# A change to a kernel

A Trainium2 kernel in raw Bass. Each change is traced through the code before it is run; then its result is given, and at the end why.

## The inputs

From the reference program:

~~~python
D_MODEL = 1024
BATCH = 1
SEQ = 512
DEPTH = 1
DEC_BATCH = 1
DEC_SEQ = 32
PAST_LEN = 1024
CHUNK = 64
N_META = 16
CONV_CH = 512
CONV_WIDTH = 31
SB_HEADS = 8
SB_HEAD_DIM = 64
SB_WIDTH = SB_HEADS * SB_HEAD_DIM
MIX_WIDTH = CONV_CH + SB_WIDTH
IN_WIDTH = 2 * CONV_CH + 3 * SB_WIDTH
Q_BLOCK = 128
N_GROUPS = 4
EXPERTS_PER_GROUP = 8
N_EXPERTS = N_GROUPS * EXPERTS_PER_GROUP
TOP_K = 2
D_EXPERT = 256
EPS = 1e-6
kernel_name = 'hymba_conformer_stickbreak_hmoe_stream'
_drawn_inputs = setup_inputs
def setup_inputs(seed: int = 0) -> dict:
    key = jax.random.key(seed)
    ks = jax.random.split(key, 24)
    f32 = jnp.float32
    nrm = lambda k, shape, s: jax.random.normal(k, shape, f32) * s
    return {
        'x_prompt': nrm(ks[0], (BATCH, SEQ, D_MODEL), 1.0),
        'x_sample': nrm(ks[1], (DEC_BATCH, DEC_SEQ, D_MODEL), 1.0),
        'cache_k': nrm(ks[2], (DEPTH, DEC_BATCH, PAST_LEN, SB_HEADS, SB_HEAD_DIM), 1.0),
        'cache_v': nrm(ks[3], (DEPTH, DEC_BATCH, PAST_LEN, SB_HEADS, SB_HEAD_DIM), 1.0),
        'cache_conv': nrm(ks[4], (DEPTH, DEC_BATCH, CONV_WIDTH - 1, CONV_CH), 0.5),
        'meta_tokens': nrm(ks[5], (N_META, D_MODEL), 1.0),
        'g_mix': 1.0 + nrm(ks[6], (DEPTH, D_MODEL), 0.02),
        'w_in': nrm(ks[7], (DEPTH, D_MODEL, IN_WIDTH), D_MODEL ** -0.5),
        'conv_w': nrm(ks[8], (DEPTH, CONV_WIDTH, CONV_CH), CONV_WIDTH ** -0.5),
        'conv_b': nrm(ks[9], (DEPTH, CONV_CH), 0.02),
        'conv_ln_g': 1.0 + nrm(ks[10], (DEPTH, CONV_CH), 0.02),
        'conv_ln_b': nrm(ks[11], (DEPTH, CONV_CH), 0.02),
        'g_sb': 1.0 + nrm(ks[12], (DEPTH, SB_WIDTH), 0.02),
        'w_out': nrm(ks[13], (DEPTH, MIX_WIDTH, D_MODEL), MIX_WIDTH ** -0.5),
        'g_ffn': 1.0 + nrm(ks[14], (DEPTH, D_MODEL), 0.02),
        'w_router_group': nrm(ks[15], (DEPTH, D_MODEL, N_GROUPS), D_MODEL ** -0.5),
        'b_router_group': nrm(ks[16], (DEPTH, N_GROUPS), 0.01),
        'w_router_expert': nrm(ks[17], (DEPTH, D_MODEL, N_EXPERTS), D_MODEL ** -0.5),
        'b_router_expert': nrm(ks[18], (DEPTH, N_EXPERTS), 0.01),
        'w_expert_in': nrm(ks[19], (DEPTH, N_EXPERTS, D_MODEL, 2 * D_EXPERT), D_MODEL ** -0.5),
        'w_expert_out': nrm(ks[20], (DEPTH, N_EXPERTS, D_EXPERT, D_MODEL), D_EXPERT ** -0.5),
        'g_final': 1.0 + nrm(ks[21], (D_MODEL,), 0.02),
    }
def setup_inputs(seed=0):
    import zlib
    import numpy as np
    out = dict(_drawn_inputs(seed))
    spreads = {}
    factors = {'conv_ln_b': 3.663,
     'g_ffn': 2.726,
     'b_router_group': 8.0,
     'b_router_expert': 4.091,
     'g_final': 2.749}
    for name, (base, spread) in spreads.items():
        noise = np.random.default_rng([zlib.crc32(name.encode()), seed]).standard_normal(out[name].shape)
        drawn = base * np.exp(spread * noise) if base else spread * noise
        out[name] = __import__('jax').numpy.asarray(drawn.astype(out[name].dtype))
    for name, factor in factors.items():
        out[name] = (out[name] * factor).astype(out[name].dtype)
    return out
~~~

## The kernel

This version passes the check below. Parts that the changes do not touch are left out, as marked.

~~~python
from contextlib import ExitStack
import concourse.bass as bass
from concourse import mybir
ALU = mybir.AluOpType
ACT = mybir.ActivationFunctionType
AX = mybir.AxisListType
F32 = mybir.dt.float32
F32R = mybir.dt.float32r
BF16 = mybir.dt.bfloat16
I32 = mybir.dt.int32
U32 = mybir.dt.uint32
P = 128
# ... lines 13 to 15 left out
NI = CC // P
HEADS, HD = 8, 64
META, SEQ, TS, PAST = 16, 512, 32, 1024
TP = META + SEQ
S0 = TP + 16
COLS = S0 + TS
# ... lines 22 to 24 left out
ROWS = [P, P, P, P, COLS - 4 * P]
NC = len(ROWS)
TAPS = 31
HIST = TAPS - 1
UW = HIST + TP + HIST + TS
US = HIST + TP
EPS = 1e-6
NEG = -1.0e30
NG, EPG, NE, FE = 4, 8, 32, 256
TILE = 64
NTILE = COLS // TILE
BIGF = 65536.0
PAIRS = NE // 2
RING = 3
WI_SLOTS, WO_SLOTS, ROW_BUFS = 7, 7, 1
HALVED = 2
TAPS_EARLY = (10, 13, 13, 9, 9, 9, 9, 9, 13)
# ... lines 42 to 49 stand in the diff
WARM = 12
HSLOTS = 3
MORE_TURNED, MORE_XT, MORE_GU, MORE_SIL, MORE_ACT, MORE_ACT_TURNED, MORE_ACT_T, MORE_ROWS, MORE_SCALED = range(1, 10)
MORE = MORE_SCALED
def build(nc, x_prompt, x_sample, cache_k, cache_v, cache_conv, meta, g_mix, w_in, conv_w, conv_b,
          ln_g, ln_b, g_sb, w_out, g_ffn, w_rg, b_rg, w_re, b_re, w_ei, w_eo, g_fin,
          y_p, y_s, nk_p, nv_p, ncv_p, nk_s, nv_s, ncv_s):
    with ExitStack() as ctx:
        def sb(name, shape, dt=F32):
            return ctx.enter_context(nc.sbuf_tensor(name, shape, dt))
        def sem(name):
            return ctx.enter_context(nc.semaphore(name))
        ps = ctx.enter_context(nc.psum_tensor("ps", [P, 8, 512], F32))
        x = sb("x", [P, NC, D])
        def sb_rounded(name, cols):
            with nc.sbuf_tensor(name, [P, cols], F32R) as t:
                return t
# ... lines 67 to 72 left out
        lowf = low[:, :]
        ht = lowf[:, 0:4608].rearrange("p (k t) -> p k t", k=KD)
        qk = lowf[:, 4608:9216].rearrange("p (k t) -> p k t", k=KD)
        vflat = lowf[:, 9216:11776]
        v = vflat.rearrange("p (c n) -> p c n", c=NC)
        uflat = lowf[:, 11776:14256]
        u = uflat.rearrange("p (i t) -> p i t", i=NI)
        ident = sb("ident", [P, P])
        negs = sb("negs", [P, 2 * P])
        nones = negs[:, P:2 * P]
        identb = sb("identb", [P, P], BF16)
        later = sb("later", [P, P], BF16)
        tril = sb("tril", [P, P], BF16)
        onesb = sb("onesb", [P, P], BF16)
        vt = sb("vt", [P, 24])
        cwt = sb("cwt", [P, NI, TAPS])
        stat = sb("stat", [P, 48])
# ... lines 90 to 96 stand in the diff
        qt = qk[:, 0:NI, :]
        kt = qk[:, NI:2 * NI, :]
        h2t = [lowf[:, 4608 + 1024 * b:5632 + 1024 * b].rearrange("p (k t) -> p k t", k=KD) for b in range(2)]
        ckt = cw[:, 0:4096].rearrange("p (i s) -> p i s", i=NI)
        cv = cw[:, 4096:8192].rearrange("p (b c) -> p b c", b=8)
        wout = cw[:, :].rearrange("p (k n) -> p k n", k=8)
        def part(lo, n):
            return big[:, lo:lo + n]
        win = [part(s * 1024, 1024).rearrange("p (k n) -> p k n", k=KD) for s in range(WSLOTS)]
        wv = part(6144, 4096).rearrange("p (k n) -> p k n", k=KD)
        wv_lo = low_r[:, 4608:8704].rearrange("p (k n) -> p k n", k=KD)
        wv_hi = big_r[:, 10240:14336].rearrange("p (k n) -> p k n", k=KD)
        ckraw = part(10240, 4096).rearrange("p (b c) -> p b c", b=8)
        CW = UW - HIST
        conv = part(14336, 4 * CW).rearrange("p (i t) -> p i t", i=NI)
        yc = part(16704, NI * COLS).rearrange("p (i t) -> p i t", i=NI)
        ht_hi = cw_r[:, 0:4608].rearrange("p (k t) -> p k t", k=KD)
# ... lines 114 to 127 left out
        def two(lo):
            return part(lo, 1024).rearrange("p (a t) -> p a t", a=2)
        wts = [two(3072 + 1024 * b) for b in range(4)]
# ... lines 131 to 134 left out
        ko.append(ko[0][:, 0:1, :])
# ... lines 136 to 171 left out
        def late(lo, n):
            return cw[:, 2048 + lo:2048 + lo + n]
        def early(lo, n):
            return rest[:, 1672 + lo:1672 + lo + n]
# ... lines 176 to 178 left out
        pick.append(early(0, 64).rearrange("p (k e) -> p k e", k=2))
# ... lines 180 to 188 left out
        at = early(263, 2 * NC).rearrange("p (c k) -> p c k", c=NC)
# ... lines 190 to 193 left out
        iotile = cwt[:, :, :].rearrange("p i j -> p (i j)")[:, 0:TILE]
        ecol = cwt[:, :, :].rearrange("p i j -> p (i j)")[:, TILE:TILE + NE]
# ... lines 196 to 232 left out
        pool_chain = sem("pool_chain")
        dve_chain = sem("dve_chain")
# ... lines 235 to 264 left out
        product_ready = sem("product_ready")
        pool_tap_done = sem("pool_tap_done")
# ... lines 267 to 269 left out
        beta_ready = sem("beta_ready")
# ... lines 271 to 273 left out
        wtt_ready = sem("wtt_ready")
        av_done = sem("av_done")
# ... lines 276 to 322 left out
        scattered = [sem(f"scattered{b}") for b in range(ROW_BUFS)]
        more_free = sem("more_free")
        more_loaded = sem("more_loaded")
        more_idx = sem("more_idx")
        more_gathered = sem("more_gathered")
        more_chain = sem("more_chain")
        more_scattered = sem("more_scattered")
        experts_done = sem("experts_done")
        y_cleared = sem("y_cleared")
        y_loaded = [sem(f"y_loaded{c}") for c in range(NC)]
        gfn_loaded = sem("gfn_loaded")
        sum_ready = sem("sum_ready")
        ssq3_ready = sem("ssq3_ready")
        yo_ready = sem("yo_ready")
        yo_stored = sem("yo_stored")
        N_CONST = 14
        EARLY_CONST = 9
# ... lines 340 to 350 stand in the diff
        steps = [st for st in order if "n" in st]
        NS = len(steps)
        for s, st in enumerate(steps):
            st["s"] = s
        for q, st in enumerate(order):
            st["q"], st["bank"] = q, 2 * ((NQ - 1 - q) % 2)
        for g, sts in enumerate(groups):
            for n, st in enumerate(sts):
                st.update(g=g, first=n == 0, last=n == len(sts) - 1)
        group_end = [sts[-1]["q"] for sts in groups]
        O_BANK = (6, 7, 6, 7, 6)
        def step_at(q):
            return order[q] if 0 <= q < NQ and "n" in order[q] else None
        def group_at(q):
            return group_end.index(q) if q in group_end else None
        def mixed(c):
            return CHUNK_OF.index(c) + 1
        OUT_BANK = (4, 2, 6, 2, 6)
        MEAN_BANK, LN_BANK = 2, 0
        def tap_order():
            left, last, units = [TAPS] * NI, None, NI
            turns = [n for i in range(NI) for n in [i + 1] * TAPS_EARLY[i]]
            for n in range(NI * TAPS):
                units = turns[n] if n < len(turns) else NI
                others = [i for i in range(units) if left[i] and i != last]
                last = max(others, key=lambda i: left[i]) if others else last
                yield last, TAPS - left[last]
                left[last] -= 1
        taps = list(tap_order())
        taps_by_dve = sum(TAPS_EARLY) + STEP_TAPS
        product_of = lambda n: part(592 * (n % 4), CW)
# ... lines 382 to 387 left out
        def each_further_tile(eng, tile, before=lambda: None):
# ... lines 389 to 392 left out
                n = eng.alloc_register("tiles")
# ... lines 394 to 402 left out
        def _(sp):
# ... lines 404 to 406 left out
            for r, g in enumerate((g_mix, conv_b, ln_g, ln_b, g_sb)):
                lo = 0 if r == 0 else 8 + 4 * (r - 1)
                k = 8 if r == 0 else 4
                sp.dma_start(vecrow[lo:lo + k, :], g[0].rearrange("(k n) -> k n", k=k)).then_inc(vec_loaded, 16)
            w3 = w_in[0].rearrange("(k p) n -> p k n", p=P)
            def load_x(c):
                lo = P * c - META
                sp.dma_start(x[:, c, :], xp[lo:lo + P]).then_inc(x_loaded[c], 16)
# ... lines 415 to 423 left out
            sp.dma_start(convrow[0:TAPS, :], conv_w[0]).then_inc(convw_loaded, 16)
# ... lines 425 to 430 left out
            for j, lo in enumerate(starts):
                if j >= WSLOTS:
                    sp.wait_ge(proj_done, j - WSLOTS + 1)
                sp.dma_start(win[j % WSLOTS], w3[:, :, lo:lo + P]).then_inc(win_loaded[j % WSLOTS], 16)
                if j >= 16 - 9:
                    r = j - (16 - 9)
                    sp.wait_ge(pool_chain, 1)
# ... lines 438 to 460 left out
            sp.wait_ge(av_done, groups[1][-1]["s"] + 1)
# ... lines 462 to 464 left out
            def load_router():
                sp.wait_ge(av_done, NS)
# ... lines 467 to 544 left out
            def more(n, e, t):
# ... lines 546 to 551 left out
            each_further_tile(sp, more)
# ... lines 553 to 555 left out
            for c in range(NC):
                for k, dst in enumerate((y0[c], y1[c])):
                    lo = k * COLS + P * c
                    sp.dma_start(dst[0:ROWS[c], :], y_dram[lo:lo + ROWS[c], :]).then_inc(y_loaded[c], 16)
# ... lines 560 to 570 left out
        def _(pool):
            done = [0]
            def const(ins):
                done[0] += 1
                ins.then_inc(const_ready, 1)
# ... lines 576 to 586 left out
            const(pool.memset(yc[:, :, TP:S0], 0.0))
# ... lines 588 to 592 left out
            select(identb[:, :], ALU.is_equal, 1)
            select(later[:, :], ALU.is_ge, -1)
            select(tril[:, :], ALU.is_gt, -1)
            assert done[0] == N_CONST
            roots = [0]
            def root(t):
                roots[0] += 1
                pool.wait_ge(var_ready, roots[0])
                pool.tensor_tensor(t, t, nhalf[0:t.shape[0], :].broadcast_to(list(t.shape)), ALU.pow).then_inc(rstd_ready, 1)
            for c in range(NC):
                root(stat[0:ROWS[c], 24 + c:25 + c])
            pool.wait_ge(v_done, NC)
            pool.memset(zrows, 0.0).then_inc(pool_chain, 1)
            def tap(n):
                i, j = taps[n]
                last = tap_before[n]
                if last < taps_by_dve:
# ... lines 610 to 617 stand in the diff
                pool.tensor_tensor(yc[:, i, 0:TP], t[:, 0:TP], conv[:, i, 0:TP], ALU.add).then_inc(yc_ready, 1)
                pool.tensor_tensor(yc[:, i, S0:COLS], t[:, US:US + TS], conv[:, i, US:US + TS], ALU.add).then_inc(pool_tap_done, 1)
            def head_root(g):
                t = stat_o if g == 1 else stat_h
                roots[0] += 1
                pool.wait_ge(var_ready, roots[0])
                pool.tensor_scalar(t, t, EPS, None, ALU.add).then_inc(head_mean_ready, 1)
                pool.wait_ge(head_mean_ready, g + 1)
                pool.tensor_tensor(t, t, nhalf[:, :].broadcast_to(list(t.shape)), ALU.pow).then_inc(rstd_ready, 1)
            marks = [taps_by_dve]
            for n in POOL_TAPS:
                marks.append(marks[-1] + n)
            marks.append(NI * TAPS)
            for g in range(3):
                for n in range(marks[g], marks[g + 1]):
                    tap(n)
                head_root(g)
# ... lines 635 to 655 left out
            for c in range(NC):
# ... lines 657 to 659 left out
                root(stat[0:ROWS[c], 32 + c:33 + c])
# ... lines 661 to 691 left out
            def more(n, e, t):
# ... lines 693 to 710 left out
            def table():
                for b in range(ROW_BUFS):
                    pool.wait_ge(scattered[b], 16 * len(range(b, PAIRS - 1, ROW_BUFS)))
                pool.memset(fill, BIGF).then_inc(pool_chain, 1)
                pool.wait_ge(pool_chain, 2)
# ... lines 716 to 726 left out
            each_further_tile(pool, more, table)
            pool.sem_inc(experts_done, 1)
            for c in range(NC):
                root(stat[0:ROWS[c], 40 + c:41 + c])
        @block.tensor
        def _(pe):
# ... lines 733 to 744 left out
            def values(c, between):
# ... lines 746 to 757 left out
                elif c < NC - 1:
                    pe.wait_ge(ht_hi_ready, ROUNDED_AT[c])
                    for m, (h, wts) in enumerate(((ht_hi, wv_hi), (ht_hi, wv_lo), (ht_lo, wv_hi))):
# ... lines 761 to 764 left out
                        for k in range(KD):
                            if c == 1 and m < 2 and k % 2 == 0:
                                pe.wait_ge((w_hi_ready, w_lo_ready)[m], k // 2 + 1)
                            mm = pe.matmul(ps[:, 4 + c % 2, :], h[:, k, cols], wts[:, k, :],
# ... lines 769 to 787 left out
            for i in range(NI):
                mm = pe.transpose(ps[:, 7, 31 * i:31 * i + 31], convrow[0:TAPS, P * i:P * i + P], ident[0:TAPS, 0:TAPS])
# ... lines 790 to 795 left out
            def product(j, half, k, w, h, first, last):
                cols = slice(PROJ * half, PROJ * half + PROJ)
                return pe.matmul(ps[:, proj_bank(j) + half, 0:PROJ], w[:, k, :], h[:, k, cols], start=first, stop=last,
# ... lines 799 to 850 left out
            def scores(st):
                bank_free(st["q"])
                bank, n = st["bank"], st["n"]
                if "qb" in st:
                    i, q0 = st["i"], P * st["qb"]
                    for a in range(2):
                        pe.matmul(ps[:, bank + a, 0:n], qt[64 * a:64 * a + 64, i, q0:q0 + P],
                                  kt[64 * a:64 * a + 64, i, 0:n], start=True, stop=True)
# ... lines 859 to 863 left out
                q0, k0 = st["q0"], st["k0"]
                if st["src"] is ckt and k0 == 512:
                    for r in range(2):
                        pe.wait_ge(ckt_ready[r], 2)
                for i in range(NI):
                    for a in range(2):
                        mm = pe.matmul(ps[32 * i:32 * i + 32, bank + a, 0:n], qt[64 * a:64 * a + 64, i, q0:q0 + 32],
                                       st["src"][64 * a:64 * a + 64, i, k0:k0 + n], start=True, stop=True, skip_group_check=True)
                if st["own"]:
# ... lines 873 to 878 left out
            def turn_weights(st):
# ... lines 880 to 885 left out
                w = wts[s % 4]
                for a in range(2):
                    if n < P:
                        p0 = st["p0"]
                        mm = pe.matmul(ps[p0:p0 + n, 4 + a, 0:P], w[:, a, 0:n], ident[:, :], start=True, stop=True)
                    for b in range(n // P):
                        mm = pe.transpose(ps[:, 4 + a, P * b:P * b + P], w[:, a, P * b:P * b + P], ident[:, :])
                mm.then_inc(w_turned, 1)
            def weigh(st):
                s, g, n, w = st["s"], st["g"], st["n"], wtt[st["s"] % 2]
                pe.wait_ge(wtt_ready, s + 1)
                if st["first"]:
                    if g < 2:
                        pe.wait_ge(ckt_ready[1], 2)
                    else:
                        pe.wait_ge(mixb_ready, g - 1)
                if "qb" in st:
                    for a in range(2):
                        h = 2 * st["i"] + a
                        for b in range(n // P):
                            mm = pe.matmul(ps[:, O_BANK[g], 64 * h:64 * h + 64], w[:, a, P * b:P * b + P],
                                           v[:, b, 64 * h:64 * h + 64], start=h == 0 and b == 0, stop=True, skip_group_check=True)
                    mm.then_inc(av_done, 1)
                    return
                if st["src"] is ckt and st["k0"] == 512:
                    pe.wait_ge(cv_loaded, 16)
                for b in range(max(1, n // P)):
                    r = slice(st["p0"], st["p0"] + n) if st["own"] else slice(0, P)
                    vals = v[r, 4, :] if st["own"] else (cv if st["src"] is ckt else v)[:, st["k0"] // P + b, :]
                    for a in range(2):
                        for i in range(NI):
                            h = 2 * i + a
                            o = P * st["few"] + 64 * a
                            mm = pe.matmul(ps[32 * i:32 * i + 32, O_BANK[g], o:o + 64], w[r, a, P * b + 32 * i:P * b + 32 * i + 32],
                                           vals[:, 64 * h:64 * h + 64], start=st["first"] and a == 0, stop=True, skip_group_check=True)
                mm.then_inc(av_done, 1)
            def turn_out(g):
                pe.wait_ge(onorm_ready, g + 1)
                if g == 1:
                    for unit in range(2):
                        mm = pe.transpose(ps[:, O_BANK[g], P * unit:P * unit + P], ot[:, P * unit:P * unit + P], ident[:, :])
                else:
                    for i in range(NI):
                        mm = pe.transpose(ps[:, O_BANK[g], P * i:P * i + P], osb[g % 2][:, P * i:P * i + P], ident[:, :])
                mm.then_inc(o_turned, 1)
            def turn_ko(st):
                bank_free(st["q"])
                for c in ((0, 1), (2, 3), (4,))[st["ko"]]:
                    w = ROWS[c]
                    for i in range(NI):
                        mm = pe.transpose(ps[0:w, st["bank"] + c % 2, P * i:P * i + P], kt[:, i, P * c:P * c + w], ident[:, :])
# ... lines 937 to 944 left out
            def variance():
                pe.wait_ge(w_ready, NS)
                pe.wait_ge(sums_ready, 2)
                for c in range(NC):
                    lo = min(P * c, COLS - P)
                    mm = pe.matmul(ps[:, LN_BANK, c:c + 1], sqsum[:, lo:lo + P], nones[:, 0:1],
                                   start=c == 0, stop=True, skip_group_check=True)
                mm.then_inc(var_done, 1)
            def spread():
                pe.wait_ge(rstd_ready, LN_ROOT)
                for c in range(NC):
                    w = ROWS[c]
                    mm = pe.matmul(ps[:, LN_BANK + c // 4, P * (c % 4):P * (c % 4) + w], ln_stat[:, c:c + 1].broadcast_to([P, P]),
                                   ident[:, P - w:P], start=c % 4 == 0, stop=True, skip_group_check=True)
                mm.then_inc(spread_done, 1)
            def turn_co():
                pe.wait_ge(norm_ready, 2)
                for b, lo in enumerate((US - HIST, US + TS)):
                    for i in range(NI):
                        mm = pe.transpose(ps[0:HIST, b, P * i:P * i + P], u[:, i, lo:lo + HIST], ident[:, :])
# ... lines 965 to 991 left out
            for q in range(NQ + SUM_LAG):
# ... lines 993 to 997 left out
                if q == 0:
                    pe.wait_ge(ck_loaded, 16)
                    turn_ck(0)
                elif q == 1:
                    turn_ck(1)
                    turn_ck(2)
                elif q == 2:
                    turn_ck(3)
                if step_at(q - TURN_LAG):
                    turn_weights(step_at(q - TURN_LAG))
                if step_at(q - SUM_LAG):
                    weigh(step_at(q - SUM_LAG))
                if group_at(q - OUT_LAG) is not None:
                    turn_out(group_at(q - OUT_LAG))
                if q == NQ:
                    mean()
# ... lines 1014 to 1028 stand in the diff
                if c >= 1:
                    pe.wait_ge(h2t_ready, c)
                else:
                    pe.wait_ge(co_ready, 2)
                pt = ps[:, 0:2, :].rearrange("p b (k t) -> p (b k) t", t=P)
                for k in range(KD):
                    mm = pe.transpose(pt[:, k, 0:w], h2[c % 2][0:w, P * k:P * k + P], ident[0:w, 0:w])
                    if c == NC - 1 and k == KD // 2 - 1:
                        mm.then_inc(h2_turned, 1)
                mm.then_inc(h2_turned, 1)
            def logits(c):
                if c == 0:
                    pe.wait_ge(router_loaded, 16 * 5)
                if c >= 2:
                    pe.wait_ge(at_ready, c - 1)
                w = ROWS[c]
                pe.wait_ge(h2t_ready, c + 1)
# ... lines 1046 to 1185 left out
            def more(n, e, t):
# ... lines 1187 to 1214 left out
            each_further_tile(pe, more, banks_free)
            def sum_in(c, n, lhs, rhs, first):
                w = ROWS[c]
                lo = w * n if w < P else 0
                b = range(8)[sum_banks[c]][n]
                return pe.matmul(ps[lo:lo + w, b, :], lhs, rhs[:, 512 * n:512 * n + 512], start=first, stop=not first,
# ... lines 1221 to 1234 left out
            last = PAIRS - 1
            pe.wait_ge(xt_ready, PAIRS)
            residual_in(0)
            gate_up(last)
            residual_in(1)
            turn_act(last)
            down(last)
# ... lines 1242 to 1251 left out
        def _(act):
            def square_sum(out, src, acc):
                return act.activation(out, src, ACT.Square, accum_out=acc)
            def sumsq_input(c):
# ... lines 1256 to 1259 left out
                square_sum(sq1[0:w, :], x[0:w, c, :], stat[0:w, c:c + 1]).then_inc(ssq_ready, 1)
# ... lines 1261 to 1292 left out
            act.copy(cwt[:, :, :], ps[:, 7, 0:NI * TAPS].rearrange("p (i j) -> p i j", i=NI)).then_inc(small_ready, 1)
# ... lines 1294 to 1298 left out
            def copy_padded(dst, j, scale):
                b = proj_bank(j)
                for lo, n, src in ((0, PROJ, ps[:, b, 0:PROJ]), (PROJ, S0 - PROJ, ps[:, b + 1, 0:S0 - PROJ]),
                                   (S0, TS, ps[:, b + 1, TP - PROJ:PROJ])):
                    ins = act.activation(dst[:, lo:lo + n], src, ACT.Copy, scale=scale)
                ins.then_inc(qk_done, 1)
# ... lines 1305 to 1311 left out
            for i in range(NI):
                act.wait_ge(proj_done, 9 + 2 * i)
                copy_padded(kt[:, i, :], 8 + 2 * i, 1.0)
# ... lines 1315 to 1320 left out
            def copy_ck(n):
                b = 6 - 2 * n
                act.wait_ge(ck_turned, n + 1)
                for a in range(2):
                    ins = act.copy(ckt[:, :, P * b + P - P * a:P * b + 2 * P - P * a],
                                   ps[:, 4 + a, :].rearrange("p (i t) -> p i t", i=NI))
                ins.then_inc(ckt_ready[0], 1)
            def shares(st):
# ... lines 1329 to 1332 left out
                t = wts[s % 4][:, :, 0:n]
                if n < 384:
                    z = ps[:, bank:bank + 2, 0:n]
                    act.activation(t, z, ACT.Sigmoid).then_inc(beta_ready, 2)
                    act.activation(z, z, ACT.Sigmoid, scale=-1.0).then_inc(keep_ready, 2)
                    return
                for a in range(2):
                    z = ps[:, bank + a, 0:n]
                    act.activation(t[:, a], z, ACT.Sigmoid).then_inc(beta_ready, 1)
                    act.activation(z, z, ACT.Sigmoid, scale=-1.0).then_inc(keep_ready, 1)
            def copy_weights(st):
                s, n = st["s"], st["n"]
                act.wait_ge(w_turned, s + 1)
                if s >= 2:
                    act.wait_ge(av_done, s - 1)
                r = slice(st["p0"], st["p0"] + n) if n < P else slice(0, P)
                n = max(n, P)
                act.copy(wtt[s % 2][r, :, 0:n], ps[r, 4:6, 0:n]).then_inc(wtt_ready, 1)
            def copy_ko(st):
                b, bank = st["ko"], st["bank"]
                act.wait_ge(ko_turned, b + 1)
                if b < 2:
                    act.copy(ko[b], ps[:, bank:bank + 2, :]).then_inc(ko_ready, 1)
                    return
                act.wait_ge(ko_stored[0], 16 * 2)
                w = ROWS[4]
                act.copy(ko[2][0:w, 0, :], ps[0:w, bank, :]).then_inc(ko_ready, 1)
            def output_squares(g):
                act.wait_ge(av_done, groups[g][-1]["s"] + 1)
                if g >= 1:
                    act.wait_ge(onorm_ready, g)
                n = 256 if g == 1 else 512
                act.activation(osq[:, 0:n], ps[:, O_BANK[g], 0:n], ACT.Square, scale=HD ** -0.5).then_inc(osq_ready, 1)
# ... lines 1366 to 1372 stand in the diff
                    act.wait_ge(pool_tap_done, n - taps_by_dve - 3)
                act.activation(product_of(n), u[:, i, j:j + CW], ACT.Copy, scale=cwt[:, i, j:j + 1]).then_inc(product_ready, 1)
            for q in range(NQ + TURN_LAG):
                if group_at(q - SQUARE_LAG) is not None:
                    output_squares(group_at(q - SQUARE_LAG))
                if step_at(q):
                    shares(step_at(q))
                    if q in (0, 1):
                        copy_ck(2 * q)
                elif q < NQ and "ko" in order[q]:
                    copy_ko(order[q])
                for _ in range(PRODUCTS[q] if q < len(PRODUCTS) else 0):
                    product(products.pop(0))
# ... lines 1386 to 1391 stand in the diff
            act.wait_ge(ko_stored[1], 16 * 2)
            act.wait_ge(ko_stored[2], 16 * 2)
            act.wait_ge(norm_ready, 2)
            for i in range(NI):
                act.activation(mixt[:, i, :], yc[:, i, :], ACT.Silu, bias=vt[:, 16 + i:17 + i],
                               scale=vt[:, 12 + i:13 + i]).then_inc(mixa_ready, 1)
            def copy_h2t(c):
                w = ROWS[c]
                turned = ps[:, 0:2, :].rearrange("p b (k t) -> p (b k) t", t=P)
                act.wait_ge(h2_turned, c + 1)
                if c >= 2:
                    act.wait_ge(logit_done, c - 1)
                if c < NC - 1:
                    act.copy(h2t[c % 2][:, :, 0:w], turned[:, :, 0:w]).then_inc(h2t_ready, 1)
                    return
                act.copy(h2t[c % 2][:, 0:KD // 2, 0:w], turned[:, 0:KD // 2, 0:w]).then_inc(h2t_ready, 1)
                act.wait_ge(h2_turned, c + 2)
                act.copy(h2t[c % 2][:, KD // 2:KD, 0:w], turned[:, KD // 2:KD, 0:w]).then_inc(h2t_ready, 1)
            def sumsq_x2(c):
# ... lines 1411 to 1414 left out
                if w == P:
                    square_sum(sq2[0:w, :], x[0:w, c, :], stat[0:w, 8 + c:9 + c]).then_inc(ssq2_ready, 1)
                    return
                square_sum(sq2[0:w, 0:512], x[0:w, c, 0:512], stat[0:w, 8 + c:9 + c]).then_inc(ssq2_ready, 1)
                act.wait_ge(x2_ready, NC + 1)
                square_sum(sq2[0:w, 512:1024], x[0:w, c, 512:1024], stat[0:w, 45:46]).then_inc(ssq2_ready, 1)
            act.preload_act_table_set("natural_log_exp_and_others")
# ... lines 1422 to 1454 left out
            def more(n, e, t):
# ... lines 1456 to 1461 left out
            each_further_tile(act, more)
            silu(PAIRS - 1)
            gated_rows(PAIRS - 1)
            for c in range(NC):
# ... lines 1466 to 1469 left out
                square_sum(sq3[0:w, :], x[0:w, c, :], stat[0:w, 16 + c:17 + c]).then_inc(ssq3_ready, 1)
        @block.vector
        def _(dve):
            chain = [0]
# ... lines 1474 to 1476 left out
            def link(ins):
                chain[0] += 1
                ins.then_inc(dve_chain, 1)
                dve.wait_ge(dve_chain, chain[0])
            def rstd(dst, src, scale):
                dve.tensor_scalar(dst, src, scale, EPS, ALU.mult, ALU.add).then_inc(var_ready, 1)
                rooted[0] += 1
                dve.wait_ge(rstd_ready, rooted[0])
            def scale_input(c):
                w = ROWS[c]
                dve.wait_ge(ssq_ready, c + 1)
                rstd(stat[0:w, 24 + c:25 + c], stat[0:w, c:c + 1], 1.0 / D)
                if c >= 2:
                    dve.wait_ge(h_turned, c - 1)
                dve.tensor_scalar(h1[c % 2][0:w, :], x[0:w, c, :], stat[0:w, 24 + c:25 + c], None,
                                  ALU.mult).then_inc(h_ready, 1)
            def copy_ht(c):
# ... lines 1494 to 1496 left out
                dve.tensor_tensor(ht[:, :, P * c:P * c + w], pt[:, :, 0:w],
                                  vt[:, 0:KD].unsqueeze(2).broadcast_to([P, KD, w]), ALU.mult).then_inc(ht_ready, 1)
            scale_input(0)
            dve.wait_ge(small_ready, 1)
            def high_part(c):
# ... lines 1502 to 1507 left out
                dve.tensor_copy(ht_hi[:, :, TP:DENSE], ht[:, :, S0:COLS]).then_inc(ht_hi_ready, 1)
            def low_part(c):
# ... lines 1510 to 1516 left out
                for lo, n, src in ((P * c, TP - P * c, P * c), (TP, 16, S0), (TP + 16, 16, S0 + 16)):
                    ins = dve.tensor_tensor(ht_lo[:, :, lo:lo + n], ht[:, :, src:src + n], ht_hi[:, :, lo:lo + n].bitcast(F32), ALU.subtract)
                    if lo < TP + 16:
                        link(ins)
                ins.then_inc(ht_lo_ready, 1)
# ... lines 1522 to 1551 left out
            def tap():
                n = tapped[0]
                i, j = taps[n]
                if j == 0:
                    ins = dve.tensor_scalar(conv[:, i, :], u[:, i, 0:CW], cwt[:, i, 0:1], vt[:, 8 + i:9 + i], ALU.mult, ALU.add)
                else:
                    dve.wait_ge(tap_done, tap_before[n] + 1)
                    ins = dve.scalar_tensor_tensor(conv[:, i, :], u[:, i, j:j + CW], cwt[:, i, j:j + 1],
                                                   conv[:, i, :], ALU.mult, ALU.add)
                ins.then_inc(tap_done, 1)
# ... lines 1562 to 1567 left out
            early = list(TAPS_EARLY)
# ... lines 1569 to 1587 left out
            def summed(total, t):
                link(dve.tensor_tensor(pair_sum, t[:, 0:2, :], t[:, 2:4, :], ALU.add))
                dve.tensor_tensor(total, pair_sum[:, 0, :], pair_sum[:, 1, :], ALU.add).then_inc(sums_ready, 1)
            def deviations():
                dve.wait_ge(mean_done, 1)
                for i in range(NI):
                    dve.scalar_tensor_tensor(halves(yc[:, i, :]), ps[:, MEAN_BANK:MEAN_BANK + 2, 0:HALF], 1.0 / CC,
                                             halves(yc[:, i, :]), ALU.mult, ALU.add).then_inc(dev_ready, 1)
            def variances():
                dve.wait_ge(var_done, 1)
                dve.tensor_scalar(ln_stat, ps[:, LN_BANK, 0:NC], -1.0 / CC, EPS, ALU.mult, ALU.add).then_inc(var_ready, 1)
            def normed():
                dve.wait_ge(spread_done, 1)
                dve.wait_ge(devsq_ready, NI)
                for lo, n, bank in ((0, 512, LN_BANK), (512, COLS - 512, LN_BANK + 1)):
                    dve.tensor_tensor(yc[:, :, lo:lo + n], ps[:, bank, 0:n].unsqueeze(1).broadcast_to([P, NI, n]),
                                      yc[:, :, lo:lo + n], ALU.mult).then_inc(norm_ready, 1)
# ... lines 1605 to 1611 stand in the diff
                    dve.tensor_tensor_scan(k, k, nones[:, 0:1].broadcast_to([P, n]), carry[:, a:a + 1] if cached else 1.0,
                                           ALU.mult, ALU.max).then_inc(left_ready, 1)
                def taken(heads):
                    dve.wait_ge(left_ready, 2 * s + heads.stop)
                    dve.wait_ge(beta_ready, 2 * s + heads.stop)
                    return dve.tensor_tensor(w[:, heads, 0:n - 1], ps[:, bank + heads.start:bank + heads.stop, 1:n],
                                             w[:, heads, 0:n - 1], ALU.mult)
                if "qb" in st and n >= 384:
                    for a in range(2):
                        scan(a)
                        ins = taken(slice(a, a + 1))
# ... lines 1623 to 1642 stand in the diff
                dve.wait_ge(osq_ready, g + 1)
                dve.tensor_reduce(t, osq[:, 0:n].rearrange("p (h d) -> p h d", d=HD), AX.X, ALU.add).then_inc(var_ready, 1)
            def heads_normed(g):
                dve.wait_ge(rstd_ready, NC + g + 1)
                if g == 0:
                    dve.wait_ge(y_cleared, 16 * 9)
                elif g >= 2:
                    dve.wait_ge(o_turned, g - 1)
                t, o, n = (stat_o, ot, 4) if g == 1 else (stat_h, osb[g % 2], HEADS)
                dve.tensor_tensor(o.rearrange("p (h d) -> p h d", d=HD), ps[:, O_BANK[g], 0:n * HD].rearrange("p (h d) -> p h d", d=HD),
                                  t.unsqueeze(2).broadcast_to([P, n, HD]), ALU.mult).then_inc(onorm_ready, 1)
            def outputs_in(g):
                dve.wait_ge(o_turned, g + 1)
                if g == 1:
                    for unit in range(2):
                        lo = 512 + 32 * (1 - unit)
                        ins = dve.tensor_tensor(mixt[:, NI:2 * NI, lo:lo + 32],
                                                ps[:, O_BANK[g], P * unit:P * unit + P].rearrange("p (i t) -> p i t", i=NI),
                                                vt[:, 20:24].unsqueeze(2).broadcast_to([P, NI, 32]), ALU.mult)
                else:
                    c = CHUNK_OF[g]
                    ins = dve.tensor_tensor(mixt[:, NI:2 * NI, P * c:P * c + P],
                                            ps[:, O_BANK[g], :].rearrange("p (i t) -> p i t", i=NI),
                                            vt[:, 20:24].unsqueeze(2).broadcast_to([P, NI, P]), ALU.mult)
                ins.then_inc(mixb_ready, 1)
            def copy_co(b):
                dve.wait_ge(co_turned, b + 1)
                dve.tensor_copy(co[b][0:HIST, :], ps[0:HIST, b, :]).then_inc(co_ready, 1)
            def copy_ck(n):
                b = 6 - 2 * n
                dve.wait_ge(ck_turned, n + 1)
                for a in range(2):
                    ins = dve.tensor_copy(ckt[:, :, P * b + P - P * a:P * b + 2 * P - P * a],
                                          ps[:, 6 + a, :].rearrange("p (i t) -> p i t", i=NI))
                ins.then_inc(ckt_ready[1], 1)
            def ended(q):
                if group_at(q - MEANS_LAG) is not None:
# ... lines 1680 to 1686 stand in the diff
                if q == NQ - 1:
                    dve.wait_ge(yc_ready, NI)
                    dve.wait_ge(pool_tap_done, NI * TAPS - taps_by_dve)
                    summed(ysum, yc)
                if step_at(q):
                    weights(step_at(q))
                    if q in (0, 1):
                        copy_ck(2 * q + 1)
                ended(q)
                if tapped[0] < taps_by_dve:
                    tap()
            deviations()
            for q in range(NQ, group_end[-1] + MEANS_LAG):
                if group_at(q - NORM_LAG) is not None:
                    heads_normed(group_at(q - NORM_LAG))
                ended(q)
            dve.wait_ge(devsq_ready, NI)
# ... lines 1704 to 1712 left out
            def wide(t, n):
                return t.unsqueeze(2).broadcast_to([P, NC, n])
# ... lines 1715 to 1726 left out
            def normed_h2(c):
# ... lines 1728 to 1738 left out
                if w == P:
                    dve.tensor_scalar(stat[0:w, 32 + c:33 + c], stat[0:w, 8 + c:9 + c], 1.0 / D, EPS, ALU.mult, ALU.add).then_inc(var_ready, 1)
                else:
                    link(dve.tensor_scalar(stat[0:w, 8 + c:9 + c], stat[0:w, 8 + c:9 + c], 1.0 / D, EPS, ALU.mult, ALU.add))
                    dve.wait_ge(ssq2_ready, c + 2)
                    dve.scalar_tensor_tensor(stat[0:w, 32 + c:33 + c], stat[0:w, 45:46], 1.0 / D, stat[0:w, 8 + c:9 + c],
# ... lines 1745 to 1748 left out
                dve.tensor_scalar(h, h, stat[0:w, 32 + c:33 + c], None, ALU.mult).then_inc(h2_ready, 1)
            def choose(c):
# ... lines 1751 to 1759 left out
                link(dve.scalar_tensor_tensor(le3, gother[0:w].unsqueeze(2).broadcast_to([w, NG, EPG]), -NEG, le3,
# ... lines 1761 to 1764 left out
                link(dve.tensor_tensor(pick[c][0:w], io32[0:w].unsqueeze(1).broadcast_to([w, 2, NE]),
                                       picked[0:w].unsqueeze(2).broadcast_to([w, 2, NE]), ALU.is_equal))
                dve.tensor_tensor(mb[0:w, NE * c:NE * c + NE], pick[c][0:w, 0, :], pick[c][0:w, 1, :], ALU.add).then_inc(picks_ready, 1)
            def place_at(c):
# ... lines 1769 to 1771 left out
                if c < 2:
                    for k in range(2):
                        link(dve.tensor_tensor(few32[0:w], pos, pick[c][0:w, k, :], ALU.mult))
                        ins = dve.tensor_reduce(at[0:w, c, k:k + 1], few32[0:w], AX.X, ALU.add)
                        if k == 0:
                            link(ins)
                else:
                    t = tmp[0:w, 0:2 * NE].rearrange("p (k e) -> p k e", k=2)
                    link(dve.tensor_tensor(t, pos.unsqueeze(1).broadcast_to([w, 2, NE]), pick[c][0:w], ALU.mult))
                    ins = dve.tensor_reduce(at[0:w, c, :], t, AX.X, ALU.add)
                ins.then_inc(at_ready, 1)
                dve.wait_ge(at_ready, c + 1)
            def places(c):
                w = ROWS[c]
                dve.tensor_tensor(place[c][0:w], iotile[0:w].unsqueeze(1).broadcast_to([w, 2, TILE]),
                                  at[0:w, c, :].unsqueeze(2).broadcast_to([w, 2, TILE]), ALU.is_equal).then_inc(places_ready, 1)
            def entries(c):
                w = ROWS[c]
                dve.tensor_tensor(entry[c][0:w], pick[c][0:w].unsqueeze(2).broadcast_to([w, 2, 2, NE]),
                                  low2[0:w, c].unsqueeze(3).broadcast_to([w, 2, 2, NE]), ALU.mult).then_inc(entries_ready, 1)
# ... lines 1792 to 1795 left out
            link(dve.scalar_tensor_tensor(beyond, colid, float(S0), beyond, ALU.is_lt, ALU.mult))
# ... lines 1797 to 1830 left out
            dve.tensor_tensor(c3(ex), lg[:, :, NG:NG + NE], m1.unsqueeze(2).broadcast_to([P, NC, NE]), ALU.subtract).then_inc(gsub_ready, 1)
# ... lines 1832 to 1847 left out
            for c in range(NC):
                w = ROWS[c]
                dve.tensor_tensor(gentry[c][0:w], pick[c][0:w], g12[0:w, c, :].unsqueeze(2).broadcast_to([w, 2, NE]),
                                  ALU.mult).then_inc(gentry_ready, 1)
            def further_tiles():
# ... lines 1853 to 1858 left out
                for c in range(NC):
                    link(dve.tensor_tensor(t5[:, c], pick[c], ecol.unsqueeze(1).broadcast_to([P, 2, NE]), ALU.mult))
# ... lines 1861 to 1869 left out
            def gates_in():
                dve.wait_ge(gates_summed, 1)
                dve.tensor_copy(tab[:, :, 2:3], ps[:, 7, 0:PAIRS].unsqueeze(2)).then_inc(tab_ready, 1)
# ... lines 1873 to 1893 left out
            def more(n, e, t):
# ... lines 1895 to 1901 left out
            each_further_tile(dve, more)
# ... lines 1903 to 1911 left out
            def add_experts(c):
# ... lines 1913 to 1918 left out
                for n in range(2):
                    cols = slice(512 * n, 512 * n + 512)
                    ins = dve.tensor_tensor(x[0:w, c, cols], y0[c][0:w, cols], ps[w * n:w * n + w, range(8)[sum_banks[c]][n], :], ALU.add)
                ins.then_inc(sum_ready, 1)
            def mean_square(c):
                w = ROWS[c]
                dve.wait_ge(ssq3_ready, c + 1)
                dve.tensor_scalar(stat[0:w, 40 + c:41 + c], stat[0:w, 16 + c:17 + c], 1.0 / D, EPS, ALU.mult, ALU.add).then_inc(var_ready, 1)
                rooted[0] += 1
            def norm_out(c):
                w = ROWS[c]
                dve.wait_ge(rstd_ready, before + c + 1)
                dve.scalar_tensor_tensor(yo[c][0:w, :], x[0:w, c, :], stat[0:w, 40 + c:41 + c], gfn[0:w, :],
# ... lines 1932 to 1958 left out
def kernel(**inputs):
# ... lines 1960 to 1965 left out
    for name in _INS:
        a = _np.ascontiguousarray(inputs[name])
        arrays[f"in_{name}"] = a
        args.append(nc.dram_tensor(f"in_{name}", a.shape, _mybir.dt.from_np(a.dtype), kind="ExternalInput").ap())
    for i, shape in enumerate(_OUTS):
        args.append(nc.dram_tensor(f"out_{i}", shape, _mybir.dt.float32, kind="ExternalOutput").ap())
# ... lines 1972 to 1974 left out
~~~

## The check

Each version is built for the chip and then run in the instruction-level simulator with its race detector on. The run must end, and the outputs must be finite and agree with the reference within bounds. A version can fail by a data race, a semaphore race, a deadlock, NaN or inf, wrong values, a read of memory that it has not written, or a refusal by the build. The simulator fills memory that was never written with NaN and refuses most reads of bytes that still belong to an earlier tile.

## Change 1, to the kernel above

~~~diff
--- before.py
+++ after.py
@@ -42,8 +42,8 @@
 WV_PARTS = 4
 ROUNDED_AT = {1: 1, 2: 2, 0: 3, 3: 4, 4: 5}
 STEP_TAPS = 4
-POOL_TAPS = (8, 8, 6)
-PRODUCTS = (1, 1, 1, 1, 2, 1, 1, 2, 1, 1, 2, 1, 1, 1, 1, 2, 1, 1, 1, 1, 1, 1)
+POOL_TAPS = (10, 7, 6)
+PRODUCTS = (1, 1, 1, 1, 1, 0, 1, 0, 1, 0, 1, 1, 0, 1, 0, 1, 1, 0, 1)
 TURN_LAG, SUM_LAG = 2, 3
 SQUARE_LAG, MEANS_LAG, NORM_LAG, OUT_LAG = 4, 4, 6, 7
 WSLOTS = 6
@@ -90,7 +90,7 @@
         stat_o = sb("stat_o", [P, 4])[:, :]
         stat_h = sb("stat_h", [P, HEADS])[:, :]
         ln_stat = stat[:, 0:NC]
-        carry = stat[:, 5:7]
+        carries = [stat[:, 5:7], stat[:, 13:15]]
         nhalf = sb("nhalf", [P, 1])
         bias36 = sb("bias36", [P, NG + NE])
         mixt = ht
@@ -340,11 +340,12 @@
         def many(qb):
             return [dict(qb=qb, i=i, n=P * qb + P, lo=512 - P * qb - P) for i in range(NI)]
         def few(unit, q0, p0, keys):
-            sts = [dict(few=unit, q0=q0, p0=p0, own=True, n=32, lo=keys, src=kt, k0=q0)]
+            sts = [dict(few=unit, q0=q0, p0=p0, own=True, n=32, src=kt, k0=q0, more=True)]
             for k0 in range(keys - 512, -1, -512):
-                sts.append(dict(few=unit, q0=q0, p0=p0, own=False, n=512, lo=k0, src=ckt if unit == 0 else kt, k0=k0))
+                sts.append(dict(few=unit, q0=q0, p0=p0, own=False, n=512, src=ckt if unit == 0 else kt, k0=k0, more=k0 > 0))
             return sts
-        groups = [many(0), few(1, 512, 0, 512) + few(0, S0, 32, PAST), many(1), many(2), many(3)]
+        new, kept = few(1, 512, 0, 512), few(0, S0, 32, PAST)
+        groups = [many(0), [new[0], kept[0], new[1], kept[1], kept[2]], many(1), many(2), many(3)]
         CHUNK_OF = (0, 4, 1, 2, 3)
         order = groups[0] + [dict(ko=0)] + groups[1] + [dict(ko=1)] + groups[2] + [dict(ko=2)] + groups[3] + groups[4]
         NQ = len(order)
@@ -610,8 +611,14 @@
                     pool.wait_ge(tap_done, last + 1)
                 else:
                     pool.wait_ge(pool_tap_done, last - taps_by_dve + 1)
-                t = product_of(n)
-                pool.wait_ge(product_ready, n - taps_by_dve + 1)
+                t, m = product_of(n), n - taps_by_dve
+                if m % 2:
+                    if m >= 4:
+                        pool.wait_ge(pool_tap_done, m - 3)
+                    pool.tensor_scalar(t, u[:, i, j:j + CW], cwt[:, i, j:j + 1], None, ALU.mult).then_inc(pool_chain, 1)
+                    pool.wait_ge(pool_chain, 1 + m // 2 + 1)
+                else:
+                    pool.wait_ge(product_ready, m // 2 + 1)
                 if j < TAPS - 1:
                     pool.tensor_tensor(conv[:, i, :], t, conv[:, i, :], ALU.add).then_inc(pool_tap_done, 1)
                     return
@@ -1014,15 +1021,15 @@
             pe.wait_ge(wtt_ready, NS)
             pe.wait_ge(wout_loaded, 16)
             project(0, LATE[0:4])
+            variance()
             pe.wait_ge(dev_ready, NI)
             project(1, LATE[0:4])
             for g in range(len(groups)):
                 if group_end[g] + OUT_LAG >= NQ + SUM_LAG:
                     turn_out(g)
-            variance()
+            spread()
             pe.wait_ge(mixb_ready, NC)
             project(2, LATE[0:4])
-            spread()
             def turn_h2(c):
                 w = ROWS[c]
                 pe.wait_ge(h2_ready, c + 1)
@@ -1366,7 +1373,7 @@
             def deviation_square(i):
                 act.wait_ge(dev_ready, i + 1)
                 act.square(lnsq[:, i, :], yc[:, i, :]).then_inc(devsq_ready, 1)
-            products = list(range(taps_by_dve, NI * TAPS))
+            products = list(range(taps_by_dve, NI * TAPS, 2))
             def product(n):
                 i, j = taps[n]
                 if n - taps_by_dve >= 4:
@@ -1386,6 +1393,7 @@
                 if step_at(q - TURN_LAG):
                     copy_weights(step_at(q - TURN_LAG))
             assert not products
+            act.preload_act_table_set("silu_and_others")
             for i in range(NI):
                 deviation_square(i)
             output_squares(NC - 1)
@@ -1605,7 +1613,7 @@
             def weights(st):
                 s, n, bank = st["s"], st["n"], st["bank"]
                 cached = "few" in st and not st["own"]
-                w = wts[s % 4]
+                w, carry = wts[s % 4], carries[st.get("few", 0)]
                 def scan(a):
                     dve.wait_ge(keep_ready, 2 * s + a + 1)
                     k = ps[:, bank + a, 0:n][:, ::-1]
@@ -1623,20 +1631,23 @@
                     ins.then_inc(w_ready, 1)
                     return
                 if cached:
-                    dve.wait_ge(dve_chain, carried[0])
-                for a in range(2):
-                    scan(a)
-                if cached:
-                    dve.wait_ge(beta_ready, 2 * s + 2)
-                    dve.tensor_tensor(w[:, :, n - 1:n], w[:, :, n - 1:n], carry.unsqueeze(2), ALU.mult).then_inc(dve_chain, 1)
+                    dve.wait_ge(dve_chain, carried[st["few"]])
+                    for a in range(2):
+                        dve.wait_ge(beta_ready, 2 * s + a + 1)
+                        ins = dve.tensor_tensor(w[:, a, n - 1:n], w[:, a, n - 1:n], carry[:, a:a + 1], ALU.mult)
+                        scan(a)
+                    ins.then_inc(dve_chain, 1)
                     chain[0] += 1
-                if "few" in st and not st["last"] and st["k0"] + n != PAST + n:
+                else:
+                    for a in range(2):
+                        scan(a)
+                if st.get("more"):
                     dve.wait_ge(left_ready, 2 * s + 2)
                     if cached:
                         dve.wait_ge(dve_chain, chain[0])
                     dve.tensor_copy(carry.unsqueeze(2), ps[:, bank:bank + 2, 0:1]).then_inc(dve_chain, 1)
                     chain[0] += 1
-                    carried[0] = chain[0]
+                    carried[st["few"]] = chain[0]
                 taken(slice(0, 2)).then_inc(w_ready, 1)
             def head_means(g):
                 t, n = (stat_o, 256) if g == 1 else (stat_h, 512)
@@ -1680,7 +1691,7 @@
                     head_means(group_at(q - MEANS_LAG))
                 if group_at(q - OUT_LAG) is not None:
                     outputs_in(group_at(q - OUT_LAG))
-            carried = [0]
+            carried = [0, 0]
             for q in range(NQ):
                 if group_at(q - NORM_LAG) is not None:
                     heads_normed(group_at(q - NORM_LAG))
~~~

### Trace

1. The hunks in order.
- H1: `POOL_TAPS` becomes (10, 7, 6); `PRODUCTS` has 19 entries.
- H2: `carries` are `stat[:, 5:7]` and `stat[:, 13:15]`.
- H3: group 1 is interleaved as new[0], kept[0], new[1], kept[1], kept[2]; `lo` is dropped, `more` added; touches `O_BANK[1]` = 7.
- H4: Pool makes odd products itself; `product_of`, `pool_chain`, `pool_tap_done`, `product_ready`.
- H5: PE moves `variance()` and `spread()` earlier; bank `LN_BANK` = 0 and 1, `w_ready`, `sums_ready`, `rstd_ready`.
- H6: ACT makes even products only.
- H7: ACT preloads a table set.
- H8, H9: DVE `weights` uses a carry per unit, multiply placed before each scan; `dve_chain`, `beta_ready`.
- H10: `carried = [0, 0]`.

2. Counts. `sum(TAPS_EARLY)` = 94, so `taps_by_dve` = 98 and Pool has 124 − 98 = 26 taps, m = 0..25. ACT makes 13 products. The new `PRODUCTS` sums to 5 (entries 0-4) + entries 6, 8, 10, 11, 13, 15, 16, 18 = 13, so `assert not products` holds. The old sum was 19 + 6 = 25 over... recount: 22 entries with four 2s give 26, matching. Marks: 98, 108, 115, 121, 124; `range(3)` runs taps to 121, and the last three fall in lines left out.

3. Carry columns. `stat` uses 0-4 (sums, `ln_stat`), 8-12 (`8 + c`), 16-20, 24-28, 32-36, 40-45. Columns 13, 14 are free in the printed lines. Unit 0 uses 5:7, unit 1 uses 13:15. new[0] (`more=True`) writes 13:15 before new[1] reads; kept[0] writes 5:7, kept[1] (k0 = 512, `more` true) reads then rewrites, kept[2] (k0 = 0) reads. Each reader runs `dve.wait_ge(dve_chain, carried[st["few"]])` first. The rewrite waits `left_ready` 2s+2 (both scans) and `dve_chain` at `chain[0]`; that increment sits on the a = 1 multiply only, and the a = 0 multiply precedes scan(0) on the strict FIFO queue. `taken` writes columns 0:n−1, disjoint from column n−1.

4. Accumulation in bank 7 for group 1: `start=st["first"] and a == 0`. The Trainium skill, "PSUM — Partial Sum Buffer", states that a first matmul clears the written bits of the whole bank on its quadrants, and later ones overwrite where clear and add where set. new[0] starts each quadrant i at columns 128:192. Unit 1 owns 128:256, unit 0 owns 0:128, disjoint columns. kept[0] finds bits clear and overwrites; new[1], kept[1], kept[2] add. No second start occurs. new[0] and kept[0] are both short steps at `p0` 0 and 32, in `wtt[0]` and `wtt[1]`. The step with `src is ckt and k0 == 512` moves no earlier: q = 8 before (5, 6 new; 7, 8, 9 kept), q = 8 after. `cv_loaded` and `ckt_ready` waits keep their place.

5. The `pool_chain` count. The memset of `zrows` gives 1. Odd tap m increments once and waits `1 + m // 2 + 1`: m = 1 waits 2, m = 13 waits 8, m = 25 waits 14. Each equals the count including its own product, so the add reads a finished `t`.

6. Other waiters on `pool_chain`. SP runs `sp.wait_ge(pool_chain, 1)`; the first increment is the memset, and tap products follow only on Pool after it. Can the m = 1 increment land before the memset's? Pool cores are not a barrier, but each core serves the memset first, and the product also follows the `product_ready` wait and add of m = 0. This wait keeps its meaning.

7. `table()` on Pool:
`pool.memset(fill, BIGF).then_inc(pool_chain, 1)` then `pool.wait_ge(pool_chain, 2)`.
Before: the count was 1, the memset made 2, and the wait meant "fill is written". After: 13 odd taps bring the count to 14 before `table` runs; the memset makes 15; the wait for 2 is met at once by the m = 1 product. The constant is outside the diff. Does anything else order the memset against what follows? The next lines (716-726) are left out, so the reader of `fill` is not visible. The printed lines show a wait that directly follows its producer and no longer waits on it. The Trainium skill, "GPSIMD Engine Reference", warns that consecutive Pool instructions are no barrier and that a completion wait is needed; a DMA issued from Pool likewise has only a wait or an explicit drain before it to order it. `table` is passed as `before` to `each_further_tile`; whether it runs inside or outside a condition is in lines left out. The wait is dead whenever `table` runs, and the memset's write is unordered with its consumer.

8. Product slots. Slot is n % 4, so even m and odd m use separate slots. ACT's product m waits `pool_tap_done` m − 3 for the add of m − 4; Pool's odd product carries the same wait. Even taps wait `product_ready` m//2+1: m = 0 waits 1, m = 24 waits 13. Sound. Pool's new reads of `u` and `cwt`: both SBUF, legal. ACT wrote `cwt` before product m = 0, whose `product_ready` Pool has seen, and that product lies behind ACT's first `shares`. The `tap_done` waits tie Pool to DVE taps that read the same `u`; the writer of `u` is left out.

9. Deadlock between ACT products and head roots. Pool does m = 0..9, then `head_root(0)`. ACT issues m = 0, 2, 4, 6, 8 at q = 0..4; group 0 ends at q = 3, squares at q = 7. Pool needs `tap_done` up to 98, delivered by DVE at q = 0..3. ACT's m = 8 at q = 4 waits for 5 adds, available after DVE q = 3. DVE needs root 0 at q = 9. Root 1 follows m = 16 (ACT q = 11), needed at DVE q = 15; root 2 follows m = 22 (q = 16), needed at q = 20. DVE wants all 26 at q = 23; m = 24 issues at q = 18. No cycle.

10. PE order. `variance()` waits `w_ready` NS and `sums_ready` 2, now before `pe.wait_ge(dev_ready, NI)`. DVE gives the second sum after `devsq_ready` NI, behind `deviations()` and a loop q = 24..26 with `group_end[-1] + MEANS_LAG` = 27. That loop handles group 3 (end 19): norm at 25, `outputs_in` at 26 needing `o_turned` 4, given by PE at q = 26 in its loop. No cycle there. `spread()` follows `turn_out(4)`, which needs `onorm_ready` 5; the DVE order at 1704-1712 is left out. `project(0)` writes bank 4, `project(1)` bank 2 still after `dev_ready`. `spread` overwrites bank 0 after `rstd_ready`, which follows DVE's read in `variances`.

11. H7 and `lo`. The preload uses a method already in the file; the set name is not confirmed by the Trainium skill. No printed line reads `st["lo"]`.

12. Weighing. Steps 2-6 and 8-11 close on printed lines. Step 7 stands: the wait for 2 is satisfied by an early tap product, and the `fill` memset loses its order with the following access. An already-passed threshold met by a long-ordered increment is more likely reported as the unordered access to `fill` than as a semaphore race. The forecast is a data race on `fill` in `table()`.

Verdict before the run: it fails with a data race (chance of passing: 14 in 100).

### Result

The version failed with a data race.

~~~text
PsumBankConflict: PSUM bank conflict (core 0): PE WRITE(ps) and the earlier PE WRITE(ps) both use PSUM bank 7, partitions 0-31, and nothing orders them: the earlier instruction is PE instruction #1058 and engine PE is only synchronized with PE instructions through #1053. PSUM collision: two Tensor Engine matmuls from different row tiles (stationary operands at SBUF partitions 0 and 32, tiling mode 32x32) write the same PSUM bank quadrant (partitions 0-31 and 0-31) without ordering. The PE array runs different row tiles of one tiling mode concurrently; on trn2 this is NRT error 1004 (PSUM_COLLISION) at 4 or more fp32 columns per matmul and silently wrong sums at 1-2 columns.
Prior Instruction I-2040 :  PE Matmult out=[dt.float32@ps_set+3776:[[4096, 32], [1, 64]]] in=[dt.float32@low_set+11328:[[14256, 32], [1, 64]], dt.float32@big_set+7680:[[24576, 32], [1, 32]]] start_tensor_calc=False stop_tensor_calc=True tile_size=(32, 32) tile_position=(0, 0) 
Current Instruction I-2064 :  PE Matmult wait:S[wtt_ready]>=6 out=[dt.float32@ps_set+3584:[[4096, 32], [1, 64]]] in=[dt.float32@low_set+467456:[[14256, 32], [1, 64]], dt.float32@big_set+794624:[[24576, 32], [1, 32]]] start_tensor_calc=False stop_tensor_calc=True tile_size=(32, 32) tile_position=(32, 0) 
~~~

## Trying a fix

The message names two PE writes in bank 7, partitions 0-31: I-2040 (#1058) from row tile 0, I-2064 from row tile 32. Offset 3776 is 7*512 + 192: new[0], a = 1, i = 0. Offset 3584 is kept[0], a = 0, i = 0. Interleaving made these 32-row steps adjacent. The wait `wtt_ready` >= 6 only covers `turn_weights` of step 5, issued before `weigh` of step 4, hence #1053; formerly new[1] lay between. Disjoint columns do not help. A repair must make an own step wait for the previous step's `av_done`, keeping the interleave. Separately, step 7's dead wait on `pool_chain` remains; a semaphore of its own for odd products restores every old count, likely including left-out ones.

~~~diff
--- before.py
+++ after.py
@@ -265,4 +265,5 @@
         product_ready = sem("product_ready")
         pool_tap_done = sem("pool_tap_done")
+        pool_product = sem("pool_product")
         sums_ready = sem("sums_ready")
         z_ready = sem("z_ready")
@@ -616,6 +617,6 @@
                     if m >= 4:
                         pool.wait_ge(pool_tap_done, m - 3)
-                    pool.tensor_scalar(t, u[:, i, j:j + CW], cwt[:, i, j:j + 1], None, ALU.mult).then_inc(pool_chain, 1)
-                    pool.wait_ge(pool_chain, 1 + m // 2 + 1)
+                    pool.tensor_scalar(t, u[:, i, j:j + CW], cwt[:, i, j:j + 1], None, ALU.mult).then_inc(pool_product, 1)
+                    pool.wait_ge(pool_product, m // 2 + 1)
                 else:
                     pool.wait_ge(product_ready, m // 2 + 1)
@@ -901,4 +902,6 @@
             def weigh(st):
                 s, g, n, w = st["s"], st["g"], st["n"], wtt[st["s"] % 2]
+                if st.get("own"):
+                    pe.wait_ge(av_done, s)
                 pe.wait_ge(wtt_ready, s + 1)
                 if st["first"]:
~~~

At kept[0], s = 5, `av_done` >= 5 is met by the last matmul of new[0], so every write from row tile 0 has finished; at new[0] the wait is for 4, already issued by PE, so no cycle arises. Odd products count 1 to 13 on their own semaphore, and `pool_chain` is 2 after `fill` again. One more semaphore is needed, whose room rests on left-out lines. Later left-out waits touched by the moved `variance` and `spread` are the remaining risk. Chance of passing: 80 in 100.

The patched version passed the check.

The run confirms that the matmuls are ordered; the patched version was not run on a chip. `pe.wait_ge(av_done, s)` cures the conflict and keeps the interleave; new[0] itself did not need it. The `pool_product` hunk was not tested alone, and its benefit to left-out counts is a guess. The "must" of the try is too strict: the wait could stand under a test for kept[0], or `copy_weights` of kept[0] could wait for `av_done` 5.

## Why change 1 failed

The rule is in the message: matmuls from different row tiles of one tiling mode that write one PSUM bank quadrant need an order. Before the change kept[0] was s = 6, and `copy_weights` waited for `av_done` 5, which covered new[0]. As s = 5 it waits for 4, group 0 only. An actual overlap gives error 1004 on a chip; whether the transposes between the pair prevent one was not run.

The trace in hindsight. The forecast of a data race was right, but by a wrong cause. Step 4 noted both short steps "at `p0` 0 and 32", checked written bits and columns, and did not ask what orders the two row tiles. Step 12's "Steps 2-6 and 8-11 close on printed lines" is false for step 4, and also for steps 2, 8 and 10, each of which names lines that are left out.

Step 7 decided the forecast. Its count of 14 before `table` needs the last three taps, whose calls are left out; the printed loop alone reaches 12. The wait for 2 is met early either way, but "unordered with its consumer" rested on left-out lines. The failing run reported nothing on `fill`, and the patched version moves the odd products to `pool_product`, so neither run settles whether that dead wait would have failed. The patched version's pass shows no deadlock in the left-out DVE order that step 10 left open.

To carry over. Where matmuls from different row tiles of one tiling mode write the same PSUM bank quadrant, check that a wait, direct or through another engine, or an explicit drain puts the later one after the earlier one's completion. When steps are reordered, recount lagged waits such as `av_done` s − 1 with the new step numbers, since they may have supplied that order only indirectly.
